# A change to a kernel

A Trainium2 kernel in raw Bass. Each change is traced through the code before it is run; then its result is given, and at the end why.

## The inputs

From the reference program:

~~~python
D_MODEL = 1024
BATCH = 1
SEQ = 512
DEPTH = 1
DEC_BATCH = 8
DEC_SEQ = 1
PAST_LEN = 1024
PAGE_SIZE = 128
HEAD_DIM = 64
HEADS_PER_GROUP = 4
ATTN_GROUPS = ((128, 1), (512, 4), (2048, 16))
N_GROUPS = 3
N_ATTN_HEADS = HEADS_PER_GROUP * N_GROUPS
ATTN_WIDTH = N_ATTN_HEADS * HEAD_DIM
ATTN_OUT_WIDTH = HEADS_PER_GROUP * HEAD_DIM
BAND_BLOCK = 128
CONV_WIDTH = D_MODEL // 2
CONV_K = 3
N_EXPERT_GROUPS = 4
EXPERTS_PER_GROUP = 8
N_EXPERTS = N_EXPERT_GROUPS * EXPERTS_PER_GROUP
TOP_K_IN_GROUP = 2
EXPERT_FF = D_MODEL // 4
IN_COLS = 3 * ATTN_WIDTH + 3 * CONV_WIDTH + 2 * D_MODEL
RMS_EPS = 1e-6
kernel_name = 'hybrid_dilated_shortconv_hmoe_step'
_drawn_inputs = setup_inputs
def setup_inputs(seed: int = 0) -> dict:
    key = jax.random.key(seed)
    ks = jax.random.split(key, 28)
    def nrm(k, shape, scale):
        return scale * jax.random.normal(k, shape, jnp.float32)
    def kv_shape(window):
        return (DEPTH, DEC_BATCH, min(window, PAST_LEN), 2, HEADS_PER_GROUP, HEAD_DIM)
    return {
        'x_prompt': nrm(ks[0], (BATCH, SEQ, D_MODEL), 1.0),
        'x_sample': nrm(ks[1], (DEC_BATCH, DEC_SEQ, D_MODEL), 1.0),
        'cache_kv_w128': nrm(ks[2], kv_shape(ATTN_GROUPS[0][0]), 1.0),
        'cache_kv_w512': nrm(ks[3], kv_shape(ATTN_GROUPS[1][0]), 1.0),
        'cache_kv_w2048': nrm(ks[4], kv_shape(ATTN_GROUPS[2][0]), 1.0),
        'cache_conv': nrm(ks[5], (DEPTH, DEC_BATCH, CONV_K - 1, CONV_WIDTH), 1.0),
        'c_prompt': nrm(ks[6], (BATCH, D_MODEL), 1.0),
        'c_sample': nrm(ks[7], (DEC_BATCH, D_MODEL), 1.0),
        'g_mix': 1.0 + nrm(ks[8], (DEPTH, D_MODEL), 0.02),
        'w_ada': nrm(ks[9], (DEPTH, D_MODEL, 6 * D_MODEL), 0.5 * D_MODEL ** -0.5),
        'b_ada': nrm(ks[10], (DEPTH, 6 * D_MODEL), 0.02),
        'w_in': nrm(ks[11], (DEPTH, D_MODEL, IN_COLS), D_MODEL ** -0.5),
        'conv_w': nrm(ks[12], (DEPTH, CONV_K, CONV_WIDTH), CONV_K ** -0.5),
        'w_pa': nrm(ks[13], (DEPTH, ATTN_OUT_WIDTH, D_MODEL), ATTN_OUT_WIDTH ** -0.5),
        'w_pb': nrm(ks[14], (DEPTH, CONV_WIDTH, D_MODEL), CONV_WIDTH ** -0.5),
        'w_o': nrm(ks[15], (DEPTH, D_MODEL, D_MODEL), D_MODEL ** -0.5),
        'g_ffn': 1.0 + nrm(ks[16], (DEPTH, D_MODEL), 0.02),
        'w_router_group': nrm(ks[17], (DEPTH, D_MODEL, N_EXPERT_GROUPS), D_MODEL ** -0.5),
        'b_router_group': nrm(ks[18], (DEPTH, N_EXPERT_GROUPS), 0.01),
        'w_router_expert': nrm(ks[19], (DEPTH, D_MODEL, N_EXPERTS), D_MODEL ** -0.5),
        'b_router_expert': nrm(ks[20], (DEPTH, N_EXPERTS), 0.01),
        'w_gate_e': nrm(ks[21], (DEPTH, N_EXPERTS, D_MODEL, EXPERT_FF), D_MODEL ** -0.5),
        'w_up_e': nrm(ks[22], (DEPTH, N_EXPERTS, D_MODEL, EXPERT_FF), D_MODEL ** -0.5),
        'w_down_e': nrm(ks[23], (DEPTH, N_EXPERTS, EXPERT_FF, D_MODEL), EXPERT_FF ** -0.5),
        'g_final': 1.0 + nrm(ks[24], (D_MODEL,), 0.02),
    }
def setup_inputs(seed=0):
    import zlib
    import numpy as np
    out = dict(_drawn_inputs(seed))
    spreads = {}
    factors = {'cache_kv_w128': 4.087,
     'cache_kv_w512': 2.921,
     'g_ffn': 4.638,
     'b_router_group': 8.0,
     'b_router_expert': 8.0,
     'g_final': 2.814}
    for name, (base, spread) in spreads.items():
        noise = np.random.default_rng([zlib.crc32(name.encode()), seed]).standard_normal(out[name].shape)
        drawn = base * np.exp(spread * noise) if base else spread * noise
        out[name] = __import__('jax').numpy.asarray(drawn.astype(out[name].dtype))
    for name, factor in factors.items():
        out[name] = (out[name] * factor).astype(out[name].dtype)
    return out
~~~

## The kernel

This version passes the check below. Parts that the changes do not touch are left out, as marked.

~~~python
from contextlib import ExitStack
import numpy as np
import concourse.bass as bass
from concourse import mybir
F32 = mybir.dt.float32
F32R = mybir.dt.float32r
I32 = mybir.dt.int32
U32 = mybir.dt.uint32
ALU = mybir.AluOpType
ACT = mybir.ActivationFunctionType
AX = mybir.AxisListType
P = 128
D = 1024
KD = D // P
TP = 512
TS = 8
T = TP + TS
NB = TP // P
HALF = T // 2
# ... lines 20 to 28 left out
NG, EG = 4, 8
NE = NG * EG
# ... lines 31 to 36 left out
R = 64
RBITS = R.bit_length() - 1
OVER = 2 * T // (R + 1)
# ... lines 40 to 71 left out
def positions(ap, g, q, n=1):
    if g == 0:
        return ap[..., q * P:(q + n) * P]
    return ap[..., q:TP:DIL[1]]
def hybrid_step(nc, x_prompt, x_sample, kv0, kv1, kv2, cache_conv, c_prompt, c_sample, g_mix, w_ada, b_ada, w_in,
# ... lines 77 to 79 left out
    with ctx:
# ... lines 81 to 84 left out
        for name, n in (("SPLIT", 4 * D + 2 * KD * T), ("RING", WRING * D), ("UC", CF * (T + 2)), ("YC", CF * T),
                        ("CACHE", 6 * D), ("CT", T), ("VTOK", 5 * AW), ("X", 5 * D), ("M", 8 * D + 512),
                        ("QK", 2 * AT * T), ("SMALL", 3984)):
            layout[name] = at
            at += n
        with nc.sbuf_tensor("w_parts", [P, 2, 2, KD, P], F32R) as w_parts, \
                nc.sbuf_tensor("h_parts", [P, 2, KD, T], F32R) as h_parts:
            pass
        near = layout["X"]
        arena = ctx.enter_context(nc.sbuf_tensor("arena", [P, near], F32))
# ... lines 95 to 105 left out
        attnT = cube(region("X", 0, 2 * T), 2)
# ... lines 107 to 111 left out
        highest = region("QK", 0, TP, H)
        rden = region("QK", 3 * 512, TP)
# ... lines 114 to 121 left out
        mod_p = cube(region("M", 0, 4 * D), 4)
        mod_s = cube(region("M", 4 * D, 4 * D, TS), 4)
        gffn_b = region("UC", 0, D)
        ring = region("RING", 0, WRING * D).rearrange("p (s k n) -> p s k n", s=WRING, k=KD)
        uT = cube(region("UC", 0, CF * (T + 2)), CF)
        yT = cube(region("YC", 0, CF * T), CF)
        cgate = region("CT", 0, T)
# ... lines 129 to 135 left out
        h_tmp = cube(region("VTOK", D, 3 * TP), 3)
        hs_tmp = cube(region("VTOK", D + 3 * TP, KD * TS), KD)
        vtok = cube(region("VTOK", 0, 5 * AW), 5)
        vst = cube(region("X", 5 * AW, 2 * T), 2)
        crow = region("QK", 4 * D, D, 1 + TS)
        wo0_at = layout["VTOK"] + 5 * AW - 4 * D
        wo = [cube(arena[:, wo0_at:wo0_at + 4 * D], KD), cube(region("SPLIT", 0, 4 * D), KD)]
# ... lines 143 to 146 left out
        qT = cube(region("QK", 0, AT * T), AT)
        kT = cube(region("QK", AT * T, AT * T), AT)
        mergedT = cube(region("QK", 0, KD * T), KD)
        sig = cube(region("QK", KD * T, 4 * T), 4)
        h2t = cube(region("QK", KD * T, 2 * D), 2)
# ... lines 152 to 167 left out
        h2T = cube(region("SPLIT", 22 * D, D), KD)
        hg = cube(region("SPLIT", 2 * D, 2 * D), EUN)
        qk_work = 2 * AT * T - 2928
# ... lines 171 to 205 left out
        wrt = cube(take(KD * 36), KD)
# ... lines 207 to 213 left out
        rbias = etake(NG + NE)
# ... lines 215 to 225 left out
        member = cube(etake(5 * NE), 5)
        past = cube(etake(6 * NE), 6)
# ... lines 228 to 236 left out
        upper = region("M", 8 * D, P)
        ones = region("M", 8 * D + P, P)
# ... lines 239 to 243 left out
        def ltake(n):
            late[0] += n
            assert late[0] <= KD * T, late[0]
# ... lines 247 to 251 left out
        before = etake(NE)
# ... lines 253 to 271 left out
        ps = [ctx.enter_context(nc.psum_tensor(f"bank{i}", [P, 512], F32)) for i in range(8)]
        q_d = nc.dram_tensor("q_scratch", [TS, AW], F32).ap()
        mod_d = nc.dram_tensor("mod_scratch", [1 + TS, 6 * D], F32).ap()
        x_d = nc.dram_tensor("x_scratch", [T, D], F32).ap()
        h_d = nc.dram_tensor("h_scratch", [2 * T, D // 2], F32).ap()
        y_d = nc.dram_tensor("y_scratch", [4 * T, D // 2], F32).ap()
# ... lines 278 to 288 left out
        s_wo1 = [sem(f"s_wo1_{i}") for i in range(2)]
# ... lines 290 to 308 left out
        s_gfu = sem("s_gfu")
# ... lines 310 to 317 left out
        s_modr = sem("s_modr")
# ... lines 319 to 327 left out
        s_cp = sem("s_cp")
# ... lines 329 to 352 left out
        s_mrg = sem("s_mrg")
        s_wom = [sem(f"s_wom{i}") for i in range(2)]
# ... lines 355 to 359 left out
        s_h2c = sem("s_h2c")
        s_rt = sem("s_rt")
        s_const = sem("s_const")
        s_rb = sem("s_rb")
        s_mem = sem("s_mem")
        s_rank = sem("s_rank")
# ... lines 366 to 400 left out
        s_dve = sem("s_dve")
        s_pool = sem("s_pool")
        plan, batches = [], []
        halves = [(n, s) for n in range(NQKV, NEARLY) for s in range(2)]
        hc = [0]
        def more_halves(k, last=NCONV):
            while k and hc[0] < len(halves) and halves[hc[0]][0] < last:
                plan.append(("half", *halves[hc[0]]))
# ... lines 409 to 419 left out
        for i in range(NS):
# ... lines 421 to 423 left out
            batches.append(("p", i))
# ... lines 425 to 435 left out
        plan.append(("turn_u", len(batches)))
        batches.append(("u",))
        QB, PT, PV = (2, 3, 4, 5), (5, 6, 2), (3, 4)
        RB = [(4 if i == 0 else i - 1) for i in range(5)]
# ... lines 440 to 454 left out
        def _(sp):
# ... lines 456 to 470 left out
            for n in range(1, len(ORDER)):
# ... lines 472 to 484 left out
                if n == NCONV + 6:
                    sp.wait_ge(s_pv, NS)
                    sp.wait_ge(s_ustw, 32)
                    sp.dma_start(wo[0].rearrange("p k n -> p (k n)"), w_o[0]).then_inc(s_wo, 16)
                    sp.dma_start(wrt.rearrange("p k n -> p (k n)"), w_router).then_inc(s_wr, 16)
                    sp.dma_start(rbias, b_router.to_broadcast([P, NG + NE])).then_inc(s_rb, 16)
            for part in range(2):
                sp.wait_ge(s_half, 2 * (len(ORDER) - 1 + part))
                mine = slice(2 * D * part, 2 * D * (part + 1))
                sp.dma_start(wo[1].rearrange("p k n -> p (k n)")[:, mine], w_o[1][:, mine]).then_inc(s_wo1[part], 16)
            sp.wait_ge(s_proj, KD)
            for i in RB:
                sp.dma_start(x[0:rows[i], i], xp_v[i] if i < 4 else xs_v).then_inc(s_x[i], 16)
            sp.wait_ge(s_mrg, KD)
            sp.wait_ge(s_gfu, 1)
            def load_gate_up(e, slot, half):
                s1 = w_gate_up[e] if isinstance(e, int) else w_gate_up[bass.ds(e, 1)].rearrange("o j p n -> (o j) p n")
                sp.dma_start(gu_at[slot][half], s1[half]).then_inc(s_eg[slot], 16)
# ... lines 503 to 506 left out
            for e in range(3):
                for half in range(2):
                    load_gate_up(e, e, half)
# ... lines 510 to 513 left out
            def keep_x(n):
                i = RB[n]
# ... lines 516 to 519 left out
            sp.wait_ge(s_wom[1], 5)
            for half in range(2):
                load_gate_up(3, 3, half)
# ... lines 523 to 531 left out
            for half in range(2):
                load_gate_up(5, 5, half)
                load_down(5, 5, half)
            for e in range(SLOTS, NE):
                sp.wait_ge(s_gu, e - SLOTS + 1)
                for half in range(2):
                    load_gate_up(e, e % SLOTS, half)
# ... lines 539 to 555 left out
            sp.dma_start(y_s, y4[TP:T]).then_inc(s_yk[4], 16)
            for i in range(4):
                sp.dma_start(yk[:, i], y4[i * P:(i + 1) * P]).then_inc(s_yk[i], 16)
                if i == 0:
                    sp.dma_start(gfin_b, g_final.rearrange("(o d) -> o d", o=1).to_broadcast([P, D])).then_inc(s_gf, 16)
# ... lines 561 to 565 left out
        def _(pool):
# ... lines 567 to 571 left out
            def link(ins):
                own[0] += 1
                ins.then_inc(s_pool, 1)
                pool.wait_ge(s_pool, own[0])
# ... lines 576 to 579 left out
            pool.engine_nop().then_inc(s_ident, 1)
# ... lines 581 to 601 left out
            pool.engine_nop().then_inc(s_bias, 1)
# ... lines 603 to 624 left out
            pool.engine_nop().then_inc(s_bias, 1)
# ... lines 626 to 634 left out
            for g in range(G):
                if g:
                    pool.wait_ge(s_kqp, g)
                pool.dma_start(qb.rearrange("p (b f) -> p b f", b=TS),
                               q_d[:, g * OW:(g + 1) * OW].rearrange("(o b) f -> o b f", o=1)
                               .to_broadcast([P, TS, OW])).then_inc(s_qr, 16)
# ... lines 641 to 644 left out
            link(pool.engine_nop())
# ... lines 646 to 649 left out
            pool.engine_nop().then_inc(s_bias, 1)
# ... lines 651 to 657 left out
            pool.dma_start(mod_p, md[0:1].to_broadcast([P, 4, D])).then_inc(s_modr, 16)
            pool.dma_start(mod_s, md[1:1 + TS]).then_inc(s_modr, 16)
            pool.wait_ge(s_cp, len(batches))
            pool.dma_start(gffn_b, g_ffn.to_broadcast([P, D])).then_inc(s_modr, 16)
# ... lines 662 to 667 left out
            pool.iota(iota_g.rearrange("p (i g) -> p i g", g=NG), pattern=[[0, EG], [1, NG]], base=0,
                      channel_multiplier=0, **f)
            pool.iota(slot_i.rearrange("p (j s) -> p j s", j=2), pattern=[[0, 2], [1, R]], base=0,
# ... lines 671 to 674 left out
            pool.memset(upper, 1.0)
            pool.memset(ones, 1.0)
            pool.memset(past[:, 0], 0.0)
            pool.memset(member[:, 4], 0.0)
# ... lines 679 to 683 left out
            link(pool.affine_select(out=first_row, in_=first_row, compare_op=ALU.is_ge, fill=SKIP + 1.0, base=R - 1,
                                    pattern=[[0, 1]], channel_multiplier=-1))
            link(pool.affine_select(out=upper, in_=upper, compare_op=ALU.is_gt, fill=0.0, base=0,
                                    pattern=[[1, P]], channel_multiplier=-1))
            pool.engine_nop().then_inc(s_const, 1)
            for n, i in enumerate(RB):
# ... lines 690 to 692 left out
                pool.dma_start(dst, h2t[0:rows[i], n % 2]).then_inc(s_h2w[n % 2], 16)
            pool.wait_ge(s_wom[1], 5)
# ... lines 695 to 698 left out
            last_read, last_written = pool.to_reg(2 * T - 1), pool.to_reg(4 * T - 1)
# ... lines 700 to 708 left out
                return kept[:, j:j + 1]
            def gather(e, j):
                apart(s_t, e - EUN + 1)
                ix = index_of(e, j, 0, gi, s_gx)
                pool.indirect_dma_start(out=hg[:, j], out_offset=None, in_=h_d,
                                        in_offset=bass.IndirectOffsetOnAxis(ap=ix, axis=0),
                                        bounds_check=last_read, oob_is_err=False).then_inc(s_hg[j], 16)
            def scatter(e, j):
                ix = index_of(e, j, 1, si, s_sx)
                apart(s_ye, e + 1)
                pool.indirect_dma_start(out=y_d, out_offset=bass.IndirectOffsetOnAxis(ap=ix, axis=0),
                                        in_=ys[:, j], in_offset=None, bounds_check=last_written, oob_is_err=False
                                        ).then_inc(s_sc[j], 16)
            for e in range(EUN):
                gather(e, e)
            for e in range(NE):
                if e + EUN < NE:
                    gather(e + EUN, e % EUN)
                scatter(e, e % EUN)
            for j in range(EUN):
                pool.wait_ge(s_sc[j], 16 * (NE // EUN))
            pool.wait_ge(s_over, 1)
            n_over = pool.value_load(nover[0:1, 0:1], min_val=0, max_val=OVER)
            with pool.If(n_over > 0):
                with pool.Fori(0, n_over) as o:
                    apart(s_ye, o + NE)
                    gather(o + NE, 0)
                    scatter(o + NE, 0)
                    apart(s_sc[0], 16 * o + (16 * (NE // EUN) + 16))
# ... lines 738 to 743 stand in the diff
                act.wait_ge(s_h2T, 2 * n + c + 1)
                if n and c == 0:
                    act.wait_ge(s_rt, n)
                act.activation(h2T[:, 4 * c:4 * c + 4, 0:r],
                               ps[6 + c][:].rearrange("p (k t) -> p k t", k=4)[:, :, 0:r], ACT.Copy).then_inc(s_h2c, 1)
        @block.scalar
        def _(act):
            act.dma_start(crow[0:1], c_prompt).then_inc(s_c, 16)
            act.dma_start(crow[1:1 + TS], c_sample).then_inc(s_c, 16)
            act.dma_start(ccrow[0:2 * TS], cache_conv[0].rearrange("b j c -> (b j) c")).then_inc(s_c, 16)
            act.dma_start(ccrow[2 * TS:2 * TS + 3], conv_w[0]).then_inc(s_c, 16)
            act.dma_start(g8, g_mix.rearrange("o (k p) -> (o k) p", p=P)).then_inc(s_c, 16)
            act.wait_ge(s_c, 16 * 5)
            act.activation(crow, crow, ACT.Silu).then_inc(s_csilu, 1)
            act.wait_ge(s_bz, 1)
            for j in range(4):
                src = b_ada[0].rearrange("(g j n) -> j g n", g=3, j=4)[j:j + 1]
                act.dma_start(ada_bias[32 * j:32 * j + 1 + TS].rearrange("p (g s) n -> p g (s n)", g=3),
                              src.to_broadcast([1 + TS, 3, 512])).then_inc(s_bada, 16)
            for i in range(5):
                act.wait_ge(s_x[i], 16)
                at_least(act, s_sq, i)
                act.activation(region("VTOK", 0, D, rows[i]),
                               x[0:rows[i], i], ACT.Square, accum_out=ssq[0:rows[i], i:i + 1]).then_inc(s_sq, 1)
            def split(n):
                if n < len(ORDER):
                    act.wait_ge(s_win[n % WRING], 16 * (n // WRING + 1))
                    at_least(act, s_half, 2 * (n - 1))
                    act.activation(w_parts[:, n % 2, 0], ring[:, n % WRING], ACT.Copy).then_inc(s_whi, 1)
            def feature(n, s):
# ... lines 774 to 779 left out
                src = ps[s][:, 0:HALF]
                span = slice(s * HALF, (s + 1) * HALF)
                if kind in "vkq":
# ... lines 783 to 785 left out
                    act.activation(dst[:, span], src, ACT.Copy).then_inc(s_feat, 1)
                elif kind == "c":
                    if f:
                        act.wait_ge(s_u, 2 * f)
                    act.activation(cgate[:, span], src, ACT.Copy).then_inc(s_cg, 1)
                elif kind in ("ga", "gb"):
                    if n == NCONV and s == 0:
                        act.wait_ge(s_qk, NPAIR)
                    if f >= 2 and s == 0:
                        act.wait_ge(s_mrg, f - 1)
                    dst = sig[:, (0 if kind == "ga" else 2) + f % 2]
                    act.activation(dst[:, span], src, ACT.Sigmoid).then_inc(s_sig, 1)
            split(0)
            act.wait_ge(s_mod, 1)
            for k in range(KD):
# ... lines 801 to 803 left out
                for dst in (h_tmp[:, k % 3], h_parts[:, 0, k, 0:TP])[0:2 - k % 2]:
# ... lines 805 to 812 left out
            for what, *a in plan:
                if what == "half":
# ... lines 815 to 820 left out
                elif what in ("turn", "turn_u"):
# ... lines 822 to 830 left out
                    ins.then_inc(s_cp, 1)
# ... lines 832 to 847 left out
            for n, i in enumerate(RB):
# ... lines 849 to 851 left out
                for c, total in enumerate((ssq, mx)):
                    half = slice(512 * c, 512 * (c + 1))
                    act.wait_ge(s_x2, 2 * n + c + 1)
                    act.activation(h2t[0:r, n % 2, half], x[0:r, i, half], ACT.Square, scale=1.0 / 32.0,
# ... lines 856 to 885 left out
        def _(dve):
            own = [0]
            def link(ins):
                own[0] += 1
                ins.then_inc(s_dve, 1)
                dve.wait_ge(s_dve, own[0])
# ... lines 892 to 922 left out
            for j in range(2):
                m = modT[:, :, 64 + 32 * j:64 + 32 * j + 1 + TS]
                ins = dve.scalar_tensor_tensor(out=m, in0=m, scalar=1.0,
                                               in1=gmixT[:, 4 * j:4 * j + 4].unsqueeze(2).to_broadcast([P, 4, 1 + TS]),
                                               op0=ALU.add, op1=ALU.mult)
            link(ins)
            dve.engine_nop().then_inc(s_mod, 1)
# ... lines 930 to 935 left out
            link(dve.tensor_copy(h_parts[:, 0, :, TP:T], hs_tmp))
            dve.tensor_tensor(h_parts[:, 1, :, TP:T], hs_tmp, h_parts[:, 0, :, TP:T], ALU.subtract).then_inc(s_hD, 1)
            for k in range(KD):
                dve.wait_ge(s_hA, k + 1)
                if k % 2:
                    link(dve.tensor_copy(h_parts[:, 0, k, 0:TP], h_tmp[:, k % 3]))
                dve.tensor_tensor(h_parts[:, 1, k, 0:TP], h_tmp[:, k % 3], h_parts[:, 0, k, 0:TP], ALU.subtract
# ... lines 943 to 960 left out
            def feature(n, s):
                kind, _, f = ORDER[n]
                span = slice(s * HALF, (s + 1) * HALF)
                src = ps[s][:, 0:HALF]
                if s == 0:
                    split(n + 1)
                if kind == "u":
                    dve.wait_ge(s_half, 2 * n + s + 1)
                    dve.wait_ge(s_cg, 2 * f + s + 1)
                    dve.tensor_tensor(uT[:, f, 2 + s * HALF:2 + (s + 1) * HALF], src, cgate[:, span],
# ... lines 971 to 974 left out
                elif kind == "b":
                    dve.wait_ge(s_half, 2 * n + s + 1)
                    dve.tensor_tensor(yT[:, f, span], src, yT[:, f, span], ALU.mult).then_inc(s_yb, 1)
            def conv(f):
                tap = [ccT[:, f, 2 * TS + j:2 * TS + j + 1] for j in range(3)]
                for dst, src in ((yT[:, f, 0:TP], [uT[:, f, j:j + TP] for j in range(3)]),
                                 (yT[:, f, TP:T], [ccT[:, f, 0:2 * TS:2], ccT[:, f, 1:2 * TS:2],
                                                   uT[:, f, TP + 2:T + 2]])):
                    link(dve.tensor_scalar(dst, src[0], tap[0], None, ALU.mult))
                    for j in (1, 2):
                        link(dve.scalar_tensor_tensor(out=dst, in0=src[j], scalar=tap[j], in1=dst, op0=ALU.mult,
                                                      op1=ALU.add))
            flatS = scS[:, :, 0:323]
            for what, *a in plan:
                if what == "half":
# ... lines 990 to 1027 left out
                elif what == "qs":
# ... lines 1029 to 1035 left out
                    if g == G - 1:
# ... lines 1037 to 1039 left out
                        dve.tensor_tensor(flatS, flatS, m4[:, 0:4].unsqueeze(2).to_broadcast([TS, H, 323]),
                                          ALU.subtract).then_inc(s_qneg, 1)
                elif what == "pv" and a[0] % 4 == 3:
                    h = SHEETS[a[0]][0]
                    p0 = DH * (h % 2)
                    bank = ps[PV[h % 2]]
                    dve.wait_ge(s_pv, a[0] + 1)
                    link(dve.reciprocal(rden[p0:p0 + DH], bank[DH - p0:2 * DH - p0, :]))
                    dve.tensor_tensor(attnT[p0:p0 + DH, h // 2, 0:TP], bank[p0:p0 + DH, :], rden[p0:p0 + DH], ALU.mult
                                      ).then_inc(s_o, 1)
                if what == "norm_s":
                    dve.wait_ge(s_qexp, 1)
                    link(dve.tensor_reduce(m4[:, 4:8], flatS, AX.X, ALU.add))
                    link(dve.reciprocal(m4[:, 8:12], m4[:, 4:8]))
                    dve.tensor_tensor(flatS, flatS, m4[:, 8:12].unsqueeze(2).to_broadcast([TS, H, 323]),
                                      ALU.mult).then_inc(s_smp, 1)
                    dve.wait_ge(s_smp, 1)
                    own_p = scS[:, :, 320:323].rearrange("p h g -> p g h").unsqueeze(3).to_broadcast([TS, G, H, DH])
                    own_v = vtok[0:TS, NB]
                    link(dve.tensor_tensor(own_v.rearrange("p (g h d) -> p g h d", g=G, h=H),
                                           own_v.rearrange("p (g h d) -> p g h d", g=G, h=H), own_p, ALU.mult))
                    dve.tensor_reduce(selfs, own_v.rearrange("p (g f) -> p f g", g=G), AX.X, ALU.add
                                      ).then_inc(s_self, 1)
                elif what == "pv_s":
                    dve.wait_ge(s_smpv, 1)
                    link(dve.tensor_tensor(o_all, cube(ps[7][:], TS), own_b.unsqueeze(2).to_broadcast([P, TS, DH]),
                                           ALU.mult))
                    dve.tensor_reduce(o_own, o_all.rearrange("p b d -> p d b"), AX.X, ALU.add).then_inc(s_own, 1)
                elif what == "join_s":
                    dve.wait_ge(s_join, 1)
                    dve.tensor_copy(attnT[:, :, TP:T], cube(ps[7][:, 0:2 * TS], 2)).then_inc(s_smo, 1)
            for f in range(KD):
# ... lines 1072 to 1077 stand in the diff
                    span = slice(s * HALF, (s + 1) * HALF)
                    sa, sb_ = sig[:, f % 2, span], sig[:, 2 + f % 2, span]
                    dve.tensor_tensor(sa, ps[2 + s][:, 0:HALF], sa, ALU.mult)
# ... lines 1081 to 1094 stand in the diff
                i = RB[n]
                r = rows[i]
                if n == 0:
                    dve.wait_ge(s_const, 1)
# ... lines 1099 to 1105 stand in the diff
                link(dve.tensor_scalar(outside[0:r], iota_g[0:r], g_f[0:r], -BIG, ALU.not_equal, ALU.mult))
                link(dve.tensor_tensor(inside[0:r], lg[:, 0:NE], outside[0:r], ALU.add))
                link(dve.max(v_top[0:r, i], inside[0:r]))
                link(dve.max_index(e_ix[0:r], v_top[0:r, i], inside[0:r]))
                link(dve.tensor_copy(e_f[0:r, i], e_ix[0:r, 0:2]))
                link(dve.tensor_tensor(ohe[0:r, i], iota_e[0:r, 0:NE].unsqueeze(1).to_broadcast([r, 2, NE]),
                                       wide(e_f[0:r, i], NE), ALU.is_equal))
                dve.tensor_tensor(member[0:r, i], ohe[0:r, i, 0], ohe[0:r, i, 1], ALU.add).then_inc(s_mem, 1)
                dve.wait_ge(s_mem, n + 1)
                link(dve.tensor_tensor(past[:, n + 1], past[:, n], member[:, i], ALU.add))
                link(dve.tensor_tensor(oh_rows[0:r, i], ohe[0:r, i].unsqueeze(2).to_broadcast([r, 2, 2, NE]),
                                       wide(rows_of[0:r, i], NE), ALU.mult))
            def place(n):
                i = RB[n]
# ... lines 1120 to 1126 stand in the diff
            for n, i in enumerate(RB):
                r = rows[i]
                md = mod_p if i < 4 else mod_s
                h2 = h2t[0:r, n % 2]
                if n >= 2:
                    dve.wait_ge(s_h2w[n % 2], 16 * (n // 2))
                    dve.wait_ge(s_h2T, 2 * (n - 1))
                if n == 0:
                    dve.wait_ge(s_mrg, KD)
                for c in range(2):
# ... lines 1137 to 1153 stand in the diff
                dve.wait_ge(s_rstd, 5 + n + 1)
                for c in range(2):
                    half = slice(512 * c, 512 * (c + 1))
# ... lines 1157 to 1162 stand in the diff
            link(dve.tensor_tensor(ex[:, 20:25].unsqueeze(2), v_top[:, :, 1:2], v_top[:, :, 0:1], ALU.subtract))
            dve.engine_nop().then_inc(s_ex, 1)
            place(4)
            dve.wait_ge(s_pick, 1)
            dve.tensor_scalar(lists[:, :, 0:NE], cube(ps[4][:, 0:2 * NE], 2), first_row, None, ALU.add
                              ).then_inc(s_lists, 1)
            dve.tensor_scalar(per_slot[:, 0, 0:NE], ps[4][:, 0:NE], 2.0 * TP - SKIP - 0.5, None, ALU.is_lt)
            dve.tensor_scalar(per_slot[:, 1, 0:NE], ps[4][:, 0:NE], 2.0 * TP - SKIP - 0.5, None, ALU.is_gt)
            dve.wait_ge(s_exp2, 1)
            link(dve.tensor_reduce(ptop, ex[:, 0:20].rearrange("p (t g) -> p t g", t=5), AX.X, ALU.add))
            link(dve.scalar_tensor_tensor(out=wk[:, :, 0], in0=ex[:, 20:25], scalar=1.0, in1=ptop, op0=ALU.add,
                                          op1=ALU.mult))
            link(dve.reciprocal(wk[:, :, 0], wk[:, :, 0]))
            link(dve.tensor_tensor(wk[:, :, 1], ex[:, 20:25], wk[:, :, 0], ALU.mult))
            dve.tensor_tensor(oh_w, ohe, wide(wk, NE), ALU.mult).then_inc(s_ohw, 1)
            def extra_tiles():
                link(dve.tensor_copy(count, ps[7][:, 0:NE]))
                link(dve.tensor_scalar(extra_i, count, float(R - 1), None, ALU.add))
                link(dve.tensor_scalar(extra_i, extra_i, RBITS, None, ALU.arith_shift_right))
                link(dve.tensor_scalar(extra, extra_i, -1.0, None, ALU.add))
                link(dve.tensor_scalar(extra, extra, 0.0, None, ALU.max))
                link(dve.tensor_tensor_scan(upto, extra, extra, 0.0, ALU.add, ALU.bypass))
                link(dve.tensor_tensor(before, upto, extra, ALU.subtract))
            def extra_places():
                link(dve.tensor_tensor(at_tile, ohe, before.unsqueeze(1).unsqueeze(1).to_broadcast([P, 5, 2, NE]),
                                       ALU.mult))
                link(dve.tensor_reduce(bk, at_tile, AX.X, ALU.add))
                link(dve.tensor_copy(rank_i, rk))
                link(dve.tensor_scalar(rank_i, rank_i, R - 1, None, ALU.bitwise_and))
                link(dve.tensor_copy(slotk, rank_i))
                link(dve.tensor_tensor(turns, rk, slotk, ALU.subtract))
                link(dve.tensor_scalar(turns, turns, 1.0 / R, None, ALU.mult))
            def extra_rows():
# ... lines 1196 to 1198 left out
                link(dve.tensor_tensor(ov_tile, iota_e[:, 0:OVER].unsqueeze(1).unsqueeze(1)
                                       .to_broadcast([P, 5, 2, OVER]), wide(tilek, OVER), ALU.is_equal))
                dve.tensor_tensor(ov_slot, slot_i.unsqueeze(1).unsqueeze(1).to_broadcast([P, 5, 2, P]), wide(slotk, P),
# ... lines 1202 to 1205 left out
                dve.engine_nop().then_inc(s_ov, 1)
            def extra_lists():
                link(dve.tensor_tensor(owner_c[0:1], upto[0:1].unsqueeze(1).to_broadcast([1, OVER, NE]),
                                       iota_e[0:1, 0:OVER].unsqueeze(2).to_broadcast([1, OVER, NE]), ALU.is_le))
# ... lines 1210 to 1216 left out
                dve.tensor_scalar(per_slot[:, 0, NE:NTILE], got[:, 0:OVER], 2.0 * TP - SKIP - 0.5, None, ALU.is_lt)
                dve.tensor_scalar(per_slot[:, 1, NE:NTILE], got[:, 0:OVER], 2.0 * TP - SKIP - 0.5, None, ALU.is_gt)
                link(dve.tensor_copy(per_slot[:, 2, NE:NTILE], got[:, 2 * OVER:3 * OVER]))
                dve.engine_nop().then_inc(s_over, 1)
# ... lines 1221 to 1272 left out
            def summed(n):
                i = TAIL[n]
                if i == 4:
                    dve.wait_ge(s_yk[4], 16)
                    link(dve.tensor_tensor(y_s[:, 0], y_s[:, 0], y_s[:, 1], ALU.add))
                    link(dve.tensor_tensor(y_s[:, 0], y_s[:, 0], mod_s[:, 3], ALU.mult))
# ... lines 1279 to 1305 left out
        def _(pe):
# ... lines 1307 to 1315 left out
            def ada_step(a):
# ... lines 1317 to 1321 left out
                for k in (first, first + 1):
                    if a == 3 and k > first:
                        pe.wait_ge(s_ada_end, 16)
                    for j in range(4):
                        ins = pe.matmul(ps[6 + g % 2][32 * j:32 * j + 32, :], cvec[:, k],
                                        w[:, k - first, 512 * j:512 * j + 512],
                                        start=(k == 0), stop=(k == KD - 1), skip_group_check=True)
# ... lines 1329 to 1374 left out
            def half(n, s):
# ... lines 1376 to 1385 left out
            def to_rows(n):
# ... lines 1387 to 1389 left out
                src = {"v": vst[:, n % 2], "k": kT[:, f], "q": qT[:, f]}[kind]
                if kind != "q":
                    for b in range(NB):
                        pe.transpose(ps[2 + 2 * (n % 2)][:, b * P:(b + 1) * P],
                                     positions(src, f // 2 if kind == "v" else 0, b), idn)
                pe.transpose(ps[3 + 2 * (n % 2)][0:TS, 0:P], src[:, TP:T], idn).then_inc(s_tokT, 1)
            for n in range(NQKV):
                if n:
                    for s in range(2):
                        half(n, s)
# ... lines 1400 to 1404 left out
            for what, *a in plan:
                if what == "half":
                    half(*a)
                elif what == "qk":
# ... lines 1409 to 1411 left out
                    for g, q, k, off, n in sheet_blocks(PAIRS[j][0] % 4):
                        for b in range(2):
                            half_rows = slice(DH * b, DH * b + DH)
                            ins = pe.matmul(ps[QB[2 * (j % 2) + b]][:, off:off + n],
                                            positions(qT[half_rows, 2 * g + f0], g, q),
                                            positions(kT[half_rows, 2 * g + f0], g, k, n // P), start=True, stop=True,
                                            skip_group_check=True)
# ... lines 1419 to 1453 left out
                elif what in ("turn", "turn_u"):
                    i = a[0]
                    bank = ps[PT[i % 3]]
                    at_least(pe, s_cp, i - 2)
# ... lines 1458 to 1461 left out
                    else:
                        pe.wait_ge(s_u, 2 * CF)
                        for f in range(CF):
                            ins = pe.transpose(bank[0:2 + TS, f * P:(f + 1) * P], uT[:, f, TP:T + 2], idn)
                    ins.then_inc(s_pT, 1)
                elif what == "pv":
# ... lines 1468 to 1471 left out
                    pe.wait_ge(s_cp, i + 1)
                    if i % 4 == 0:
                        at_least(pe, s_o, h - 1)
                    for c, (g, q, k) in enumerate(CHUNKS[i % 4]):
                        moving = probT[:, i % 3, c * P:(c + 1) * P]
                        first, last = i % 4 == 0 and c == 0, i % 4 == 3 and c == 3
                        pe.matmul(positions(bank[p0:p0 + DH, :], g, q),
                                  vtok[:, k, g * OW + h * DH:g * OW + (h + 1) * DH], moving, start=first, stop=last,
                                  skip_group_check=True)
                        ins = pe.matmul(positions(bank[DH - p0:2 * DH - p0, :], g, q), ones_v, moving, start=first,
                                        stop=last, skip_group_check=True)
                    ins.then_inc(s_pv, 1)
                elif what == "pv_s":
                    pe.wait_ge(s_smc, 1)
                    pe.wait_ge(s_val, 16 * G)
                    for g in range(G):
                        n = KEYS[g]
                        val = cache[0:n, g].rearrange("p (b h d) -> p b h d", b=TS, h=H)
                        for h in range(H):
                            ins = pe.matmul(ps[7][32 * h:32 * h + 32, :], smT[0:n, g * H + h], val[:, :, h],
                                            start=(g == 0), stop=(g == G - 1), skip_group_check=True)
                    ins.then_inc(s_smpv, 1)
                elif what == "join_s":
                    pe.wait_ge(s_own, 1)
                    pe.wait_ge(s_self, 1)
                    for c in range(2):
                        pe.matmul(ps[7][:, c * TS:(c + 1) * TS], selfs[:, c * P:(c + 1) * P], idn[0:TS, 0:TS],
                                  start=(c == 0), stop=False, skip_group_check=True)
                    for h in range(H):
                        c, p0 = h // 2, DH * (h % 2)
                        ins = pe.matmul(ps[7][p0:p0 + DH, c * TS:(c + 1) * TS], o_own, idn[:, 32 * h:32 * h + TS],
                                        start=False, stop=True, skip_group_check=True)
                    ins.then_inc(s_join, 1)
            pe.wait_ge(s_wp, 32)
            pe.wait_ge(s_smo, 1)
            pe.wait_ge(s_cp, len(batches))
            pe.wait_ge(s_o, H)
            for f in range(KD):
                for n in (NCONV + 2 * f, NCONV + 2 * f + 1):
                    if n >= NEARLY:
                        for s in range(2):
                            half(n, s)
                if f:
                    pe.wait_ge(s_mrg, f)
                for s in range(2):
                    span = slice(s * HALF, (s + 1) * HALF)
                    for c in range(2):
                        pe.matmul(ps[2 + s][:, 0:HALF], wpa[:, c, f * P:(f + 1) * P], attnT[:, c, span],
                                  start=(c == 0), stop=(c == 1))
                    for c in range(CF):
# ... lines 1522 to 1528 stand in the diff
                for c in range(2):
                    pe.wait_ge(s_h2, 2 * n + c + 1)
                    at_least(pe, s_h2c, 2 * (n - 1) + c + 1)
                    for k in range(4):
                        ins = pe.transpose(ps[6 + c][:, k * P:k * P + r],
                                           h2t[0:r, n % 2, (4 * c + k) * P:(4 * c + k + 1) * P], idn[0:r, 0:r])
                    ins.then_inc(s_h2T, 1)
# ... lines 1536 to 1549 stand in the diff
                pe.wait_ge(s_ohs, n + 1)
                for k in range(2):
                    ins = pe.matmul(ps[4][:, 0:2 * NE], oh_slot[0:r, i, k], oh_rows[0:r, i, k].rearrange("p v e -> p (v e)"),
                                    start=(n == 0 and k == 0), stop=(n == 4 and k == 1), skip_group_check=True)
# ... lines 1554 to 1566 stand in the diff
                for k in range(KD):
# ... lines 1568 to 1583 stand in the diff
                pick(n)
            router(4)
            pick(3)
            ranks(4)
            pick(4)
            pe.matmul(ps[7][:, 0:NE], ones, past[:, 5], start=True, stop=True, skip_group_check=True)
            def weigh():
                pe.wait_ge(s_ohw, 1)
                for n, i in enumerate(RB):
                    r = rows[i]
                    for k in range(2):
                        ins = pe.matmul(ps[5][:, 0:NE], oh_slot[0:r, i, k], oh_w[0:r, i, k],
                                        start=(n == 0 and k == 0), stop=(n == 4 and k == 1), skip_group_check=True)
                ins.then_inc(s_wsl, 1)
            def turn_rows(e, j, gathered):
                b = j % 2
                pe.wait_ge(s_hg[j % EUN], gathered)
                at_least(pe, s_te, e - 1)
                for c in range(4):
                    ins = pe.transpose(ps[b][:, c * P:(c + 1) * P], hg[:, j % EUN, c::4], idn)
                ins.then_inc(s_t, 1)
            def gate_up(e, j, slot, loaded):
                b = j % 2
                pe.wait_ge(s_te, e + 1)
                pe.wait_ge(s_eg[slot], loaded)
                at_least(pe, s_am, e - 1)
                for jj in range(2):
                    for c in range(4):
                        for hh in range(2):
                            ins = pe.matmul(ps[2 + b][R * hh:R * hh + R, 0:2 * P],
                                            hTe[:, b, c * P + jj * R:c * P + jj * R + R],
                                            w_gu[slot][jj][:, c, :, hh * P:(hh + 1) * P],
                                            start=(jj == 0 and c == 0), stop=(jj == 1 and c == 3),
                                            skip_group_check=True)
# ... lines 1618 to 1622 left out
            def down(e, j, slot, loaded):
# ... lines 1624 to 1627 left out
                for hh in range(2):
                    for jj in range(2):
                        ins = pe.matmul(ps[5 + b][R * jj:R * jj + R], actT[:, b, hh * R:hh * R + R],
                                        w_dn[slot][hh][:, 512 * jj:512 * jj + 512], start=(hh == 0), stop=(hh == 1),
                                        skip_group_check=True)
# ... lines 1633 to 1637 left out
            for e in range(NE):
# ... lines 1639 to 1646 left out
                if e == 7:
                    pe.wait_ge(s_ov, 1)
                    for n, i in enumerate(RB):
                        r = rows[i]
                        for k in range(2):
                            ins = pe.matmul(ps[7][:, 128:128 + 3 * OVER], ov_slot[0:r, i, k],
                                            ov_val[0:r, i, k].rearrange("p v o -> p (v o)"),
                                            start=(n == 0 and k == 0), stop=(n == 4 and k == 1), skip_group_check=True)
# ... lines 1655 to 1665 left out
_OUTS = [(1, TP, D), (TS, 1, D), (1, 1, 128, 2, H, DH), (1, 1, 512, 2, H, DH), (1, 1, 512, 2, H, DH),
         (1, 1, 2, CW), (1, TS, 1, 2, H, DH), (1, TS, 1, 2, H, DH), (1, TS, 1, 2, H, DH), (1, TS, 2, CW)]
def laid_out(t):
# ... lines 1669 to 1674 left out
    turn = [g * EG + i for i in range(EG) for g in range(NG)]
# ... lines 1676 to 1705 left out
~~~

## The check

Each version is built for the chip and then run in the instruction-level simulator with its race detector on. The run must end, and the outputs must be finite and agree with the reference within bounds. A version can fail by a data race, a semaphore race, a deadlock, NaN or inf, wrong values, a read of memory that it has not written, or a refusal by the build. The simulator fills memory that was never written with NaN and refuses most reads of bytes that still belong to an earlier tile.

## Change 1, to the kernel above

~~~diff
--- before.py
+++ after.py
@@ -738,6 +738,8 @@
             pool.engine_nop().then_inc(s_moe, 1)
             for n, i in enumerate(TAIL):
                 inverse_root(10 + n, i)
+        logits = [ps[1][:, 448:484]] + [ps[0][:, 64 * n:64 * n + NG + NE] for n in range(1, 5)]
+        ranked = [ps[0][:, 0:NE]] + [ps[1][:, NE * n:NE * n + NE] for n in range(1, 5)]
         def copy_h2(act, n):
             r = rows[RB[n]]
             for c in range(2):
@@ -1072,6 +1074,14 @@
                 for n in (NCONV + 2 * f, NCONV + 2 * f + 1):
                     if n >= NEARLY:
                         split(n + 1)
+                if f == KD - 1:
+                    dve.wait_ge(s_modr, 48)
+                    link(dve.tensor_scalar(mod_p[:, 2], mod_p[:, 2], 1.0, None, ALU.add))
+                    link(dve.tensor_tensor(mod_p[:, 2], mod_p[:, 2], gffn_b, ALU.mult))
+                    link(dve.tensor_scalar(mod_s[:, 2], mod_s[:, 2], 1.0, None, ALU.add))
+                    link(dve.tensor_tensor(mod_s[:, 2], mod_s[:, 2], gffn_b[0:TS], ALU.mult))
+                    link(dve.tensor_copy(mod_p[R:P, 3, 0:512], mod_p[R:P, 3, 512:D]))
+                    dve.engine_nop().then_inc(s_gfu, 1)
                 dve.wait_ge(s_sig, 4 * f + 4)
                 dve.wait_ge(s_proj, f + 1)
                 for s in range(2):
@@ -1081,14 +1091,7 @@
                     ins = dve.tensor_tensor(sb_, ps[4 + s][:, 0:HALF], sb_, ALU.mult)
                 link(ins)
                 dve.tensor_tensor(mergedT[:, f], sig[:, f % 2], sig[:, 2 + f % 2], ALU.add).then_inc(s_mrg, 1)
-            dve.wait_ge(s_modr, 48)
-            link(dve.tensor_scalar(mod_p[:, 2], mod_p[:, 2], 1.0, None, ALU.add))
-            link(dve.tensor_tensor(mod_p[:, 2], mod_p[:, 2], gffn_b, ALU.mult))
-            link(dve.tensor_scalar(mod_s[:, 2], mod_s[:, 2], 1.0, None, ALU.add))
-            link(dve.tensor_tensor(mod_s[:, 2], mod_s[:, 2], gffn_b[0:TS], ALU.mult))
-            link(dve.tensor_copy(mod_p[R:P, 3, 0:512], mod_p[R:P, 3, 512:D]))
             gate_h = mod_p[:, 3, 0:512]
-            dve.engine_nop().then_inc(s_gfu, 1)
             def wide(ap, n):
                 return ap.unsqueeze(len(ap.shape)).to_broadcast([*ap.shape, n])
             def choose(n):
@@ -1099,7 +1102,7 @@
                     dve.wait_ge(s_rb, 16)
                 dve.wait_ge(s_rt, n + 1)
                 lg = lgt[0:r, i]
-                link(dve.tensor_tensor(lg[:, 0:NG + NE], ps[0][0:r, 64 * n:64 * n + 36], rbias[0:r], ALU.add))
+                link(dve.tensor_tensor(lg[:, 0:NG + NE], logits[n][0:r], rbias[0:r], ALU.add))
                 link(dve.max(g_top[0:r, i], lg[:, NE:NV]))
                 link(dve.max_index(g_ix[0:r], g_top[0:r, i], lg[:, NE:NV]))
                 link(dve.tensor_copy(g_f[0:r], g_ix[0:r, 0:1]))
@@ -1120,7 +1123,7 @@
                 r = rows[i]
                 dve.wait_ge(s_rank, n + 1)
                 link(dve.tensor_tensor(at_rank[0:r], ohe[0:r, i],
-                                       ps[1][0:r, NE * n:NE * n + NE].unsqueeze(1).to_broadcast([r, 2, NE]), ALU.mult))
+                                       ranked[n][0:r].unsqueeze(1).to_broadcast([r, 2, NE]), ALU.mult))
                 link(dve.tensor_reduce(rk[0:r, i], at_rank[0:r], AX.X, ALU.add))
                 dve.tensor_tensor(oh_slot[0:r, i], slot_i[0:r].unsqueeze(1).to_broadcast([r, 2, P]),
                                   wide(rk[0:r, i], P), ALU.is_equal).then_inc(s_ohs, 1)
@@ -1137,17 +1140,19 @@
                     half = slice(512 * c, 512 * (c + 1))
                     dve.wait_ge(s_wom[c], n + 1)
                     src = ps[2 + 2 * (n % 2) + c][0:r]
-                    if n == 0 and c == 1:
-                        src = h2[:, half]
-                        link(dve.tensor_copy(src, ps[3][R:R + r]))
+                    if n == 0:
+                        src, other = h2[:, half], h2t[0:r, 1, half]
+                        dve.tensor_copy(src, ps[6][64 * c:64 * c + r])
+                        link(dve.tensor_copy(other, ps[6][64 * c + 32:64 * c + 32 + r]))
+                        link(dve.tensor_tensor(src, src, other, ALU.add))
                     link(dve.tensor_tensor(h2[:, half], src, md[0:r, 0, half], ALU.mult))
                     if c == 0:
                         dve.wait_ge(s_x[i], 32)
                     dve.tensor_tensor(x[0:r, i, half], x[0:r, i, half], h2[:, half], ALU.add).then_inc(s_x2, 1)
-                    if n and c == 0:
+                    if n >= 2 and c == 0:
                         choose(n - 1)
-                if n:
-                    place(n - 1)
+                if n == 2:
+                    place(0)
                 dve.wait_ge(s_sq2, 2 * n + 2)
                 dve.tensor_scalar(rstd[0:r, i:i + 1], ssq[0:r, i:i + 1], mx[0:r, i:i + 1], EPS, ALU.add, ALU.add
                                   ).then_inc(s_ms, 1)
@@ -1157,6 +1162,10 @@
                     link(dve.scalar_tensor_tensor(out=h2[:, half], in0=x[0:r, i, half], scalar=rstd[0:r, i:i + 1],
                                                   in1=md[0:r, 2, half], op0=ALU.mult, op1=ALU.mult))
                     dve.tensor_tensor(h2[:, half], h2[:, half], md[0:r, 1, half], ALU.add).then_inc(s_h2, 1)
+                if n == 1:
+                    choose(0)
+                if n >= 2:
+                    place(n - 1)
             choose(4)
             dve.tensor_tensor(ex[:, 0:20].rearrange("p (t g) -> p t g", t=5), lgt[:, :, NE:NE + NG],
                               g_top[:, :, 0:1].to_broadcast([P, 5, NG]), ALU.subtract)
@@ -1522,7 +1531,7 @@
                         ins = pe.matmul(ps[4 + s][:, 0:HALF], wpb[:, c, f * P:(f + 1) * P], yT[:, c, span],
                                         start=(c == 0), stop=(c == CF - 1))
                 ins.then_inc(s_proj, 1)
-            pe.wait_ge(s_mrg, KD)
+            pe.wait_ge(s_mrg, KD - 1)
             pe.wait_ge(s_wo, 16)
             def router(n):
                 r = rows[RB[n]]
@@ -1536,14 +1545,13 @@
                 for k in range(KD):
                     if k % 4 == 0:
                         pe.wait_ge(s_h2c, 2 * n + k // 4 + 1)
-                    ins = pe.matmul(ps[0][0:r, 64 * n:64 * n + 36], h2T[:, k, 0:r], wrt[:, k], start=(k == 0),
+                    ins = pe.matmul(logits[n][0:r], h2T[:, k, 0:r], wrt[:, k], start=(k == 0),
                                     stop=(k == KD - 1), skip_group_check=True)
                 ins.then_inc(s_rt, 1)
             def ranks(n):
-                pe.wait_ge(s_mem, n + 1)
-                into = ps[1][:, NE * n:NE * n + NE]
-                pe.matmul(into, ones, past[:, n], start=True, stop=False, skip_group_check=True)
-                pe.matmul(into, upper, member[:, RB[n]], start=False, stop=True, skip_group_check=True).then_inc(s_rank, 1)
+                pe.wait_ge(s_mem, max(n + 1, 2))
+                pe.matmul(ranked[n], ones, past[:, n], start=True, stop=False, skip_group_check=True)
+                pe.matmul(ranked[n], upper, member[:, RB[n]], start=False, stop=True, skip_group_check=True).then_inc(s_rank, 1)
             def pick(n):
                 i = RB[n]
                 r = rows[i]
@@ -1554,13 +1562,19 @@
                 if n == 4:
                     ins.then_inc(s_pick, 1)
             pe.wait_ge(s_wr, 16)
-            def project_samples(c):
+            def project_samples():
+                pe.wait_ge(s_cp, len(batches))
                 for k in range(KD):
-                    if c and k % 4 == 0:
-                        pe.wait_ge(s_wo1[k // 4], 16)
-                    ins = pe.matmul(ps[2 + c][R * c:R * c + TS], mergedT[:, k, TP:T], wo[c][:, k], start=(k == 0),
-                                    stop=(k == KD - 1), skip_group_check=True)
-                ins.then_inc(s_wom[c], 1)
+                    if k == KD - 1:
+                        pe.wait_ge(s_mrg, KD)
+                    for c in range(2):
+                        if c and k % 4 == 0:
+                            pe.wait_ge(s_wo1[k // 4], 16)
+                        q = 32 * (2 * c + k % 2)
+                        ins = pe.matmul(ps[6][q:q + TS, :], mergedT[:, k, TP:T], wo[c][:, k], start=(k < 2),
+                                        stop=(k >= KD - 2), skip_group_check=True)
+                        if k == KD - 1:
+                            ins.then_inc(s_wom[c], 1)
             def project(n, c):
                 i = RB[n]
                 at_least(pe, s_x2, 2 * (n - 2) + c + 1 if n >= 2 else 0)
@@ -1568,16 +1582,16 @@
                     ins = pe.matmul(ps[2 + 2 * (n % 2) + c][:], mergedT[:, k, i * P:(i + 1) * P], wo[c][:, k],
                                     start=(k == 0), stop=(k == KD - 1))
                 ins.then_inc(s_wom[c], 1)
-            project_samples(0)
+            project_samples()
             project(1, 0)
-            project_samples(1)
             project(1, 1)
             router(0)
-            ranks(0)
             for n in range(2, 5):
                 project(n, 0)
                 router(n - 1)
                 project(n, 1)
+                if n == 2:
+                    ranks(0)
                 ranks(n - 1)
             pe.wait_ge(s_x2, 8)
             for n in range(3):
~~~

### Trace

1. Hunks in order.
 - `logits` and `ranked`: block-0 logits go to ps[1][448:484] and block-0 ranks to ps[0][0:32]. Blocks 1 to 4 keep their places.
 - DVE, merge loop: the g_ffn block (`s_modr`, mod_p, mod_s, gffn_b, `s_gfu`) moves in before the f = 7 merge.
 - `choose` and `place` read through the new names.
 - DVE, n = 0: two copies out of ps[6] are added through h2t slot 1. choose(0) moves to the end of n = 1, place(0) moves into n = 2, and place(n-1) for n >= 2 moves after the h2 writes.
 - PE: the first merge wait is KD-1. `ranks` waits `max(n + 1, 2)`.
 - PE: `project_samples` does both halves in ps[6], on four quadrants. ranks(0) is issued after project(2, 1).

2. Names. Both lists are built before the vector and tensor bodies that use them. NG + NE = 36, so 448:484 fits in 512 columns. logits[1..4] end at column 292 and ranked[1..4] cover 32:160 of ps[1]. No columns overlap.

3. Is mergedT read before it is written? PE waits `s_mrg, KD - 1` = 7, and DVE's f = 6 merge raises 7, so k = 0..6 is complete. At k = 7 `pe.wait_ge(s_mrg, KD)` comes before both matmuls. For c = 1, k = 0 waits s_wo1[0] and k = 4 waits s_wo1[1], each covering 2D columns = four k slices of 512. wo[0] is covered by `s_wo`. Those loads need only s_half of all halves, which PE has already issued. No cycle.

4. Is the sample accumulation right? q = 32 * (2c + k % 2):
 - k = 0: c = 0 gives 0, c = 1 gives 64.
 - k = 1: 32 and 96.
 - k = 4: 0 and 64.
 - k = 7: 32 and 96.
 `start=(k < 2)` falls once on each quadrant. The Trainium skill's PSUM page says a first matmul clears bits per bank and written quadrant, so k = 1 does not disturb k = 0. Each quadrant sums its four k values, and DVE adds 64c and 64c + 32, giving all eight. The output is [8, 512], exactly one bank.

5. Does the single increment at k = 7 cover quadrant 64c, last written at k = 6? The skill's TensorE page has matmuls completing in program order, column tiles included. It does.

6. Can DVE meet PE in ps[6]? s_wom[0] rises after k = 7, c = 0. DVE may then read quadrants 0 and 1 while the last matmul, c = 1, writes partitions 96:104. Same bank, two engines. The same PSUM page measured different quadrants of one bank as clean, and the c = 1 reads of quadrants 2 and 3 wait for `s_wom[1]`. Legal by quadrant; a detector stricter than that would object, which leaves some risk.

7. Is ps[6] free beforehand? PT uses bank 6 for turns, and ACT's copies are counted by s_cp; PE waits for all `len(batches)`. The merge loop uses ps[0..5]. Afterwards router(0) transposes into ps[6] only after `s_h2` 1, which DVE raises after both n = 0 halves were read. Closed.

8. Other banks. project(1, 0) and (1, 1) write ps[4] and ps[5], whose last DVE reads precede s_mrg 8, already waited. project(2, 0) into ps[2] has that wait too. router(0) into ps[1] follows ACT's last sigmoid, because DVE waits s_sig 32 before s_mrg 8.

9. DVE n = 0 copies. `tensor_copy(src, ...)` is unlinked and the next copy is linked. The queue is strict FIFO, and the counted wait after the second copy also stands behind the first before the add. `other` is h2t slot 1, rows 0:8. It overlays sig, but DVE waited s_mrg 8 after its last sig read. ACT's Square for n = 0 writes slot 0, for n = 1 only after s_x2 3. Slot 1 has no PE or DMA reader yet. The add's inputs are both SBUF at partition 0, while each copy takes one PSUM input. Legal.

10. New order on DVE against PE.
 - DVE: n = 1: x2 3, 4; h2 3, 4; choose(0). n = 2: x2 5, choose(1), x2 6, place(0), h2 5, 6, place(1). n = 3: choose(2), h2 7, 8, place(2). n = 4: choose(3), h2 9, 10, place(3). Then choose(4), place(4).
 - PE: router(0), project(2,0), router(1), project(2,1), ranks(0), ranks(1), project(3,0), router(2), and so on.

11. Same-bank overlaps?
 - choose(0) reads ps[1]. The next PE write there is ranks(1), behind s_mem 2, raised by choose(1). router(1) meanwhile writes ps[0].
 - choose(1) reads ps[0]. ranks(0) writes it behind s_mem 2, after that read. With a wait of 1 it could collide; `max(n + 1, 2)` closes it.
 - place(0) reads ps[0] after s_rank 1. ranks(1) writes ps[1], and router(2) needs s_h2c 5, hence s_h2 5, after place(0).
 - place(1) reads ps[1], now after h2 6. router(2) may run then, but in ps[0] and ps[6]/ps[7]. ranks(2) needs s_mem 3, choose(2), later on DVE.
 - choose(2) reads ps[0]; router(3) needs s_h2 7, later. place(3) against ranks(4): s_mem 5 is later. choose(4) and place(4) have no later router writer printed.

12. Deadlock? choose(0) needs s_rt 1; router(0) needs s_h2 1, 2 from n = 0 and ACT's copies. choose(1) needs s_rt 2, with h2 3, 4 already raised. The ACT loop body is partly left out, but copy_h2(1) already had to come before s_x2 6 in the old order, because choose(1) stood between x2 5 and x2 6; that demand is unchanged. place(0) needs ranks(0): project(2, 1) needs s_x2 2, and s_mem 2 is met. ranks(2) needs s_mem 3, router(2) needs h2 5, 6. pick(0..2) need s_ohs 3, given at the end of n = 3. pick(3) comes after router(4), and place(3) needs only s_rank 4. No cycle.

13. Do values survive the reorder? ranks(1) uses past[:, 1], linked in choose(0), before s_mem 2. ranks(0) uses past[:, 0] and member[:, 4], both complete. rk, ohe and oh_slot are indexed by i. ps[4] picks still wait s_x2 8, past the n = 3 read of ps[4].

14. Moved g_ffn block. DVE waits s_modr 48 before merge 7. Pool's third DMA needs s_cp of all batches, independent of merge 7. Pool's waits in lines 651 to 657 are left out; a wait there for s_proj 8 would still resolve, since the f = 7 splits are issued before the block and PE needs only s_mrg 7. One on s_mrg 8 would hang, and nothing printed suggests it. The data is written only after all three loads. SP still waits `s_mrg, KD` and then `s_gfu`, so an early s_gfu releases nothing early. The linked writes end before the nop.

15. Weighing. No fault appears in the printed lines. The riskiest access is DVE reading ps[6] quadrants 0 and 1 beside PE's last write in quadrant 3, closed by `q = 32 * (2 * c + k % 2)` with the quadrant rule. Next are the hidden Pool waits. The forecast is a pass; if not, a bank conflict reported in ps[6] would come first.

Verdict before the run: it passes the check (chance of passing: 80 in 100).

### Result

The version passed the check. It also gave the right result on a Trainium2 chip.

## Why change 1 passed

A near version failed with a data race:

~~~text
PsumBankConflict: PSUM bank conflict (core 0): PE WRITE(bank0) and the earlier DVE READ(bank0) both use PSUM bank 0, partitions 0-31, and nothing orders them: the earlier instruction is DVE instruction #360 and engine PE is only synchronized with DVE instructions through #359.
Prior Instruction I-2215 : DVE TensorTensor wait:S[s_rt]>=1 out=[dt.float32@arena_b_set+20692:[[24048, 8], [1, 36]]] in=[dt.float32@bank0_set:[[512, 8], [1, 36]], dt.float32@arena_b_set+20732:[[24048, 8], [1, 36]]] op=AluOpType.add  update:S[s_dve]++1
[cut]
~~~

From that version to this one:

~~~diff
--- before.py
+++ after.py
@@ -739,4 +739,6 @@
             for n, i in enumerate(TAIL):
                 inverse_root(10 + n, i)
+        logits = [ps[1][:, 448:484]] + [ps[0][:, 64 * n:64 * n + NG + NE] for n in range(1, 5)]
+        ranked = [ps[0][:, 0:NE]] + [ps[1][:, NE * n:NE * n + NE] for n in range(1, 5)]
         def copy_h2(act, n):
             r = rows[RB[n]]
@@ -1101,5 +1103,5 @@
                 dve.wait_ge(s_rt, n + 1)
                 lg = lgt[0:r, i]
-                link(dve.tensor_tensor(lg[:, 0:NG + NE], ps[0][0:r, 64 * n:64 * n + 36], rbias[0:r], ALU.add))
+                link(dve.tensor_tensor(lg[:, 0:NG + NE], logits[n][0:r], rbias[0:r], ALU.add))
                 link(dve.max(g_top[0:r, i], lg[:, NE:NV]))
                 link(dve.max_index(g_ix[0:r], g_top[0:r, i], lg[:, NE:NV]))
@@ -1122,5 +1124,5 @@
                 dve.wait_ge(s_rank, n + 1)
                 link(dve.tensor_tensor(at_rank[0:r], ohe[0:r, i],
-                                       ps[1][0:r, NE * n:NE * n + NE].unsqueeze(1).to_broadcast([r, 2, NE]), ALU.mult))
+                                       ranked[n][0:r].unsqueeze(1).to_broadcast([r, 2, NE]), ALU.mult))
                 link(dve.tensor_reduce(rk[0:r, i], at_rank[0:r], AX.X, ALU.add))
                 dve.tensor_tensor(oh_slot[0:r, i], slot_i[0:r].unsqueeze(1).to_broadcast([r, 2, P]),
@@ -1150,4 +1152,6 @@
                     if n >= 2 and c == 0:
                         choose(n - 1)
+                if n == 2:
+                    place(0)
                 dve.wait_ge(s_sq2, 2 * n + 2)
                 dve.tensor_scalar(rstd[0:r, i:i + 1], ssq[0:r, i:i + 1], mx[0:r, i:i + 1], EPS, ALU.add, ALU.add
@@ -1161,6 +1165,4 @@
                 if n == 1:
                     choose(0)
-                if n == 2:
-                    place(0)
                 if n >= 2:
                     place(n - 1)
@@ -1544,12 +1546,11 @@
                     if k % 4 == 0:
                         pe.wait_ge(s_h2c, 2 * n + k // 4 + 1)
-                    ins = pe.matmul(ps[0][0:r, 64 * n:64 * n + 36], h2T[:, k, 0:r], wrt[:, k], start=(k == 0),
+                    ins = pe.matmul(logits[n][0:r], h2T[:, k, 0:r], wrt[:, k], start=(k == 0),
                                     stop=(k == KD - 1), skip_group_check=True)
                 ins.then_inc(s_rt, 1)
             def ranks(n):
-                pe.wait_ge(s_mem, n + 1)
-                into = ps[1][:, NE * n:NE * n + NE]
-                pe.matmul(into, ones, past[:, n], start=True, stop=False, skip_group_check=True)
-                pe.matmul(into, upper, member[:, RB[n]], start=False, stop=True, skip_group_check=True).then_inc(s_rank, 1)
+                pe.wait_ge(s_mem, max(n + 1, 2))
+                pe.matmul(ranked[n], ones, past[:, n], start=True, stop=False, skip_group_check=True)
+                pe.matmul(ranked[n], upper, member[:, RB[n]], start=False, stop=True, skip_group_check=True).then_inc(s_rank, 1)
             def pick(n):
                 i = RB[n]
~~~

The place where it could most easily break is `choose(0)`, now issued after block 1's `s_h2` increments 3 and 4. Those increments, through ACT's copies, let router(1) write its logits to ps[0] with no wait on `choose(0)`. The line that keeps it right is `logits = [ps[1][:, 448:484]] + ...`: the late read is in bank 1, whose next PE writer, ranks(1), waits for `s_mem` 2, raised later by choose(1).

The near version kept block 0's logits in ps[0]. Its message names the DVE add with `wait:S[s_rt]>=1`, 8 rows of 36 columns in bank 0, as #360, with PE synchronized only through #359. The PE write is not printed. It is likely router(1)'s first logits matmul, and #359 likely the write that raises `s_h2` to 4.

In the original kernel choose(0) stood before block 1's `s_h2`, which protected it.

ranked[0] moves to ps[0] because in ps[1] place(0) could meet ranks(1). `place(0)` before `s_h2` 5 keeps router(2) away, and `max(n + 1, 2)` puts ranks(0) behind choose(1)'s read (variants not run). The rule, no two engines in one bank and quadrant unordered, comes from the PSUM skill page and the message.

The trace in hindsight. Step 11 decided it. It sets choose(0) in ps[1] against router(1) in ps[0], ties ranks(1) to `s_mem` 2, and closes place(0) against router(2) through `s_h2` 5. It does not spell out that ps[0] would have raced there, which the near run shows. Step 15 ranked the ps[6] quadrant overlap as riskiest. The pass leaves no report against it, and the message's "partitions 0-31" fits checking by quadrant, but no run shows that the two accesses met in time. Step 12 rested partly on left-out ACT lines and step 14 on left-out Pool waits. The pass settles that neither hangs in the simulator, and the chip run also finished correctly.

To carry over. When a PSUM read is moved past a semaphore increment that releases the other engine, list that engine's next reads and writes of the same bank and quadrant, disjoint columns included, and find the wait that puts each behind the read.
